# A change to a kernel

A Trainium2 kernel in raw Bass. Each change is traced through the code before it is run; then its result is given, and at the end why.

## The inputs

From the reference program:

~~~python
D_MODEL = 1024
BATCH = 1
SEQ = 256
DEPTH = 1
D_MIX = D_MODEL
HEAD_DIM = 64
D_ATTN = D_MIX // 2
N_Q_HEADS = D_ATTN // HEAD_DIM
N_KV_HEADS = 2
Q_PER_KV = N_Q_HEADS // N_KV_HEADS
WINDOW = 128
BLOCK = WINDOW
D_SSM = D_MIX - D_ATTN
SSM_GROUP = 16
N_SSM_GROUPS = D_SSM // SSM_GROUP
STATE = 64
D_KV = N_KV_HEADS * HEAD_DIM
D_IN = D_ATTN + 2 * D_KV + D_SSM
D_FF = ((8 * D_MODEL // 3 + 127) // 128) * 128
N_MOD = 9
EPS = 1e-6
DEPTH_2 = 2
RMS_EPS = 1e-6
D_FF_2 = 2816
MACARON_WEIGHT = 0.5
N_EVEN = (DEPTH_2 + 1) // 2
N_ODD = DEPTH_2 // 2
POOL_WIDTH = D_MODEL // 2
POOL_GROUPS = 4
POOL_GROUP_DIM = POOL_WIDTH // POOL_GROUPS
POOL_WINDOWS = (2, 4, 8, 16)
HYENA_WIDTH = D_MODEL // 2
HYENA_ORDER = 2
HYENA_SHORT_CONV = 3
HYENA_POS_DIM = 33
HYENA_FILTER_HIDDEN = 64
HYENA_FAST_DECAY_PCT = 0.3
HYENA_SLOW_DECAY_PCT = 1.5
HYENA_DECAY_TARGET = 1e-2
EVEN_IN_WIDTH = POOL_WIDTH + (HYENA_ORDER + 1) * HYENA_WIDTH
EVEN_OUT_WIDTH = POOL_WIDTH + HYENA_WIDTH
def setup_inputs(seed=0):
    out = dict(first_inputs(seed))
    for name, value in second_inputs(seed + 1).items():
        if name != "x":
            out[name + "_2"] = value
    return out
def setup_inputs(seed=0):
    import zlib
    import numpy as np
    out = dict(_drawn_inputs(seed))
    spreads = {}
    factors = {'g_pre_ff1': 3.622,
     'g_post_ff1': 4.798,
     'ssm_a_re': 8.0,
     'ssm_log_step': 2.886,
     'ssm_b_re': 3.159,
     'ssm_b_im': 3.277,
     'ssm_c_re': 3.066,
     'ssm_c_im': 3.217,
     'ssm_b_glu': 8.0,
     'g_attn_out': 2.694,
     'g_ssm_out': 3.086,
     'g_pre_ff2': 3.872,
     'g_post_ff2': 5.959,
     'pool_scale_2': 3.084,
     'mla_q_norm_g_2': 8.0,
     'mla_kv_norm_g_2': 8.0}
    for name, (base, spread) in spreads.items():
        noise = np.random.default_rng([zlib.crc32(name.encode()), seed]).standard_normal(out[name].shape)
        drawn = base * np.exp(spread * noise) if base else spread * noise
        out[name] = __import__('jax').numpy.asarray(drawn.astype(out[name].dtype))
    for name, factor in factors.items():
        out[name] = (out[name] * factor).astype(out[name].dtype)
    return out
~~~

## The kernel

This version passes the check below. Parts that the changes do not touch are left out, as marked.

~~~python
import math
from contextlib import ExitStack
import numpy as np
import concourse.bass as bass
from concourse import mybir
F32 = mybir.dt.float32
F32R = mybir.dt.float32r
I32 = mybir.dt.int32
ALU = mybir.AluOpType
ACT = mybir.ActivationFunctionType
AX = mybir.AxisListType
P = 128
D = 1024
KT = D // P
SEQ = 256
MT = SEQ // P
# ... lines 17 to 19 left out
RING = 6
# ... lines 21 to 26 left out
ADA_RING = 5
ADA_MIDDLE = (2, 3, 4, 6, 7)
ADA_FIRST = 2 * KT
# ... lines 30 to 43 left out
COLS = {}
# ... lines 45 to 59 left out
def build_program(nc, panels, ada, cols, rows, sinks, ssm_mats, skip, tables, pool_mats, rope, near,
                  pool_w, decay, mlp_w, feats, x_in, out, spectrum, last_stage):
    ctx = ExitStack()
    with ctx:
# ... lines 64 to 67 left out
        X = sb("X", [P, MT, D])
# ... lines 69 to 76 left out
        ident = sb("ident", [P, P])
        ones = sb("ones", [P, P])
        mods = sb("mods", [P, 6, KT])
# ... lines 80 to 84 left out
        def region(at, *shape):
            size = int(np.prod(shape))
            assert at + size <= ARENA, (at, shape)
            v = arena[:, at:at + size]
            if len(shape) == 2:
                return v.rearrange("p (a b) -> p a b", b=shape[1])
            if len(shape) == 3:
                return v.rearrange("p (a b c) -> p a b c", b=shape[1], c=shape[2])
            return v
        gated_sum = region(0, MT, D)
# ... lines 95 to 101 stand in the diff
        ada_ring = region(6144, ADA_RING, D)
        gate_row = region(11264, D)
# ... lines 104 to 115 left out
        def col(name, i=0, n=1):
            at, _ = COLS[name]
            return C[:, at + i:at + i + n]
        bank = [ctx.enter_context(nc.psum_tensor(f"bank{i}", [P, 512], F32)) for i in range(8)]
        raw_loaded = [sem(f"raw_loaded{i}") for i in range(RING)]
        ada_loaded = [sem(f"ada_loaded{i}") for i in range(ADA_RING)]
# ... lines 122 to 124 left out
        ada_used = sem("ada_used")
# ... lines 126 to 138 left out
        def split_hi(act, g0, i=0):
            slot = g0 % RING
            act.wait_ge(raw_loaded[slot], 16 * (g0 // RING + 1) + 16 * i)
            if g0 >= RING:
                act.wait_ge(panel_used, g0 - (RING - 1) + RING * i)
            act.activation(w_hi[:, slot, :], raw[:, slot, :], ACT.Copy).then_inc(hi_ready, 1)
        def split_lo(dve, g0, i=0):
            slot = g0 % RING
# ... lines 147 to 149 left out
        def act_panels(act, first, n):
            for g in range(first, min(first + n, TOTAL)):
                split_hi(act, g)
# ... lines 153 to 161 left out
        def channel_product(pe, out_ap, g0, i=0, k_tiles=KT, at=0, k0=0, used=True, norm=None):
            slot = g0 % RING
# ... lines 164 to 174 left out
        def token_quarter(pe, g0, q, xh, xl, start, stop):
            slot, m, w = g0 % RING, q // 2, quarter(q)
# ... lines 177 to 206 left out
        diag_done = sem("diag_done")
        turned = sem("turned")
# ... lines 209 to 213 left out
        diag = sb("diag", [P, MT, P])
# ... lines 215 to 225 left out
        def norm_scalars(n):
            if n in (0, 1, 2):
                return pre_scale[:, n, :], mods[:, 2 * n, :]
            at, _ = COLS["norm_g"]
            return C[:, at + (n - 3) * KT:at + (n - 2) * KT], None
        def mean_square(act, q, source, at):
            return act.activation(squares[:, q, :], source, ACT.Square, scale=D ** -0.5,
                                  accum_out=stat[:, at + q:at + q + 1])
        def quarter(q):
# ... lines 235 to 241 stand in the diff
                    act.wait_ge(x_done, 4 * (n - 1) + i + 1)
                mean_square(act, q, X[:, q // 2, quarter(q)], SS).then_inc(square_done, 1)
        def turned_out(n, k):
            b, half = (4 + k % 4, k // 4) if plain(n) else (4 + k // 2, k % 2)
            return bank[b][:, half * SEQ:(half + 1) * SEQ]
        def of_channel(n, k):
            return KT * n + (k if plain(n) else k | 1) + 1
        def norm_act_rest(act, n):
            sc, sh = norm_scalars(n)
            for k in range(KT):
                act.wait_ge(turned, of_channel(n, k))
                act.activation(h_hi[:, k, :], turned_out(n, k), ACT.Identity, scale=sc[:, k:k + 1],
                               bias=0.0 if sh is None else sh[:, k:k + 1]).then_inc(h_hi_done, 1)
# ... lines 255 to 268 left out
        def row_act(act, n):
            act.wait_ge(row_product, rows_before(n) + 1)
            act.activation(rstd_row[:, :], row_bank(n)[:, 0:SEQ], ACT.Copy).then_inc(row_done, 1)
        def row_bank(n):
            return bank[3 if STAGES[n][0] == "ffn" else 6]
        def row_pe(pe, n):
            pe.wait_ge(diag_done, 2 * n + 2)
# ... lines 276 to 283 left out
        def diag_dve(dve, n):
            for m in range(MT):
                dve.wait_ge(rstd_done, 2 * n + m + 1)
                dve.tensor_scalar(diag[:, m, :], ident[:, :], stat[:, RS + m:RS + m + 1], None,
                                  ALU.mult).then_inc(diag_done, 1)
        def half_dve(dve, order):
            order(dve.tensor_scalar(stat[:, HALF_RS:HALF_RS + 2], stat[:, RS:RS + 2], 0.5, None, ALU.mult))
        def low_dve(dve, n, order, lo=0, hi=KT):
            sc, sh = norm_scalars(n)
            for k in range(lo, hi):
                dve.wait_ge(h_hi_done, of_channel(n, k))
                ps = turned_out(n, k)
                hi_part = h_hi[:, k, :].bitcast(F32)
                if sh is None:
# ... lines 298 to 305 left out
            return 4 * (n - 1) + by_quarter(n - 1).index(2 * m + half) + 1
        def turn_pe(pe, n, k, m):
# ... lines 308 to 313 stand in the diff
                    pe.wait_ge(x_done, added(n, 0, m))
                    for k in range(4):
# ... lines 316 to 318 left out
                for k in range(4):
                    pe.wait_ge(h_lo_done, KT * n + k + 1)
                    first(k)
# ... lines 322 to 324 left out
                for k in range(4, KT):
                    pe.wait_ge(h_lo_done, KT * n + k + 1)
# ... lines 327 to 339 stand in the diff
        silu_done = sem("silu_done")
        hidden_done = sem("hidden_done")
# ... lines 342 to 355 left out
        def ffn_pe(pe, n):
# ... lines 357 to 378 left out
            def tiles(lo, hi):
                with pe.Fori(lo, hi) as i:
                    up(2, i)
# ... lines 382 to 389 stand in the diff
                near_map_pe(pe)
                tiles(4, 5)
# ... lines 392 to 411 left out
        def ffn_act(act, n):
            base, s0, at = FIRST[("ffn", n)], FT * n, STAGES.index(("ffn", n))
            def hidden(f, i=0):
                if plain(at):
                    act.wait_ge(gate_scaled, gates_before(n) + f + 1 + 2 * i)
                    act.activation(ffn_buf[:, f % 2, :], gate_buf[:, f % 2, :],
                                   ACT.Silu).then_inc(silu_done, 1)
                else:
                    act.wait_ge(panel_used, base + (3 * f + 1 if f else 2) + RING * i)
                    act.activation(ffn_buf[:, f % 2, :], gate_out(at, f), ACT.Silu).then_inc(silu_done, 1)
                act.wait_ge(hidden_done, s0 + f + 1 + 2 * i)
                act.activation(f_hi[:, f % 2, :], ffn_buf[:, 2 + f % 2, :],
                               ACT.Copy).then_inc(f_hi_done, 1)
# ... lines 425 to 454 left out
        def ffn_dve(dve, n, order):
# ... lines 456 to 476 left out
            def tiles(lo, hi, middle=False, late=False):
                with dve.Fori(lo, hi) as i:
                    for f in (2, 3):
# ... lines 480 to 485 left out
                        elif late and f == 3:
                            hidden(f, i, between=lambda: ada_add_late(dve, i))
# ... lines 488 to 493 stand in the diff
            if n == 0:
# ... lines 495 to 548 left out
        def boundary_dve(dve, kind, n, at, order):
# ... lines 550 to 560 left out
            if plain(at + 1):
# ... lines 562 to 564 left out
                diag_dve(dve, at + 1)
# ... lines 566 to 568 left out
        c_ready = sem("c_ready")
        x_loaded = sem("x_loaded")
        small_loaded = sem("small_loaded")
# ... lines 572 to 576 left out
        column_sums = sem("column_sums")
        mods_done = sem("mods_done")
        gate_sums = sem("gate_sums")
        c_act = stat[:, 16:16 + KT]
        def ada_multiply_add(dve, a, dst, src, c):
# ... lines 582 to 595 stand in the diff
            dve.wait_ge(gate_1_loaded, 16 * (ADA_RING if k < ADA_RING else KT))
            ada_multiply_add(dve, ADA_GATE_1 + k, acc_gate_1, ada_ring[:, slot, :], c_act[:, k:k + 1])
        def ada_add_middle(dve, c, i):
            a = ADA_FIRST + c
            slot = a % ADA_RING
            dve.wait_ge(ada_loaded[slot], 16 * (a // ADA_RING + 1) + 16 * i)
            c_k = c_act.rearrange("p (k o) -> p k o", o=1)[:, i, :]
            ada_multiply_add(dve, a + ADA_RING * i, acc[:, c, :], ada_ring[:, slot, :], c_k)
        def ada_add_late(dve, i):
            dve.wait_ge(late_loaded, 16 + 16 * i)
            c = c_act.rearrange("p (k o) -> p k o", o=1)
            ada_multiply_add(dve, ADA_GATE_2 + i, acc_gate_2, late_panel, c[:, i, :])
        def sum_columns(pe, part, to, at):
            mm = None
            for k in range(KT):
# ... lines 611 to 625 stand in the diff
        def gate_pe(pe, r, part, banks, second_wait=None):
            pe.wait_ge(ada_used, (ADA_GATE_1, ADA_GATE_2, ADA_GATE_2 + KT)[r])
# ... lines 628 to 639 left out
        def ada_middle_pe(pe):
            pe.wait_ge(ada_used, ADA_GATE_1)
            pe.wait_ge(map_evacuated, INPUT_MAP)
            for j in range(4):
# ... lines 644 to 650 stand in the diff
            order(dve.scalar_tensor_tensor(out=pre_scale[:, 1, :], in0=mods[:, 3, :], scalar=1.0,
                                           in1=col("g_pre", 8, 8), op0=ALU.add, op1=ALU.mult))
            dve.scalar_tensor_tensor(out=pre_scale[:, 2, :], in0=mods[:, 5, :], scalar=1.0,
                                     in1=col("g_pre", 16, 8), op0=ALU.add,
                                     op1=ALU.mult).then_inc(mods_done, 1)
            gate_dve(dve, 0, (7, 6), order)
        def start_gate(pool, order, dst, r):
            order(pool.memset(dst, 0.0))
            pool.dma_start(dst[0:1, :], rows[r:r + 1, :]).then_inc(acc_ready, 16)
        def load_gain(pool, r):
            pool.dma_start(gate_row, rows[3 + r:4 + r, :].partition_broadcast(P)).then_inc(
                gain_loaded, 16)
        def ada_middle_pool(pool, order):
            pool.wait_ge(h_lo_done, KT)
            order(pool.memset(acc[:, 1:, :], 0.0))
            start_gate(pool, order, acc[:, 0, :], 0)
        def load_gate_1(pool, lo, hi):
            for k in range(lo, hi):
                a = ADA_GATE_1 + k
                pool.wait_ge(ada_used, a - (ADA_RING - 1))
                pool.dma_start(ada_ring[:, a % ADA_RING, :], ada[a]).then_inc(gate_1_loaded, 16)
# ... lines 672 to 676 left out
        def gate_2_pool(pool, order):
# ... lines 678 to 680 left out
            with pool.Fori(0, KT) as i:
                pool.wait_ge(ada_used, ADA_GATE_2 + i)
# ... lines 683 to 695 left out
        def round_off(dve, order, arg, k, turns, hi, lo):
            order(dve.tensor_scalar(k, arg, turns, MAGIC, ALU.mult, ALU.add))
# ... lines 698 to 711 stand in the diff
            order(dve.tensor_tensor(pr(XR), pr(DT), col("a_re", 0, 16), ALU.mult))
            order(dve.tensor_tensor(pr(YI), pr(DT), col("a_im", 0, 16), ALU.mult))
            round_off(dve, order, pr(YI), pr(T1), 1.0 / TWO_PI, TWO_PI_HI, TWO_PI_LO)
            dve.tensor_scalar(pr(YI), pr(YI), PI_BELOW, -PI_BELOW, ALU.min,
                              ALU.max).then_inc(angles_ready, 1)
        def params_rest_dve(dve, order):
            dve.wait_ge(angles_done, 3)
            order(dve.tensor_scalar(pr(REC), pr(TANH), -1.0, 1.0, ALU.mult, ALU.add))
            order(dve.reciprocal(pr(REC), pr(REC)))
            order(dve.scalar_tensor_tensor(out=pr(RAD), in0=pr(TANH), scalar=1.0, in1=pr(REC),
                                           op0=ALU.add, op1=ALU.mult))
            order(dve.scalar_tensor_tensor(out=pr(EM1), in0=pr(TANH), scalar=2.0, in1=pr(REC),
                                           op0=ALU.mult, op1=ALU.mult))
            order(dve.scalar_tensor_tensor(out=pr(COSM1), in0=pr(SINH), scalar=-2.0, in1=pr(SINH),
                                           op0=ALU.mult, op1=ALU.mult))
            order(dve.tensor_scalar(pr(COS), pr(COSM1), 1.0, None, ALU.add))
            order(dve.tensor_tensor(pr(LR), pr(EM1), pr(COS), ALU.mult))
            order(dve.tensor_tensor(pr(LR), pr(LR), pr(COSM1), ALU.add))
            order(dve.tensor_tensor(pr(LI), pr(RAD), pr(SIN), ALU.mult))
            are, aim = col("a_re", 0, 16), col("a_im", 0, 16)
            order(dve.tensor_tensor(pr(T0), are, are, ALU.mult))
            order(dve.tensor_tensor(pr(T1), aim, aim, ALU.mult))
            order(dve.tensor_tensor(pr(INV), pr(T0), pr(T1), ALU.add))
            order(dve.reciprocal(pr(INV), pr(INV)))
            order(dve.tensor_tensor(pr(T0), pr(LR), are, ALU.mult))
            order(dve.tensor_tensor(pr(T1), pr(LI), aim, ALU.mult))
            order(dve.tensor_tensor(pr(T0), pr(T0), pr(T1), ALU.add))
            order(dve.tensor_tensor(pr(CR), pr(T0), pr(INV), ALU.mult))
            order(dve.tensor_tensor(pr(T0), pr(LI), are, ALU.mult))
            order(dve.tensor_tensor(pr(T1), pr(LR), aim, ALU.mult))
            order(dve.tensor_tensor(pr(T0), pr(T0), pr(T1), ALU.subtract))
            dve.tensor_tensor(pr(CI), pr(T0), pr(INV), ALU.mult).then_inc(params_done, 1)
        def params_act(act):
            act.wait_ge(angles_ready, 1)
            act.activation(pr(SIN), pr(YI), ACT.Sin).then_inc(angles_done, 1)
            act.activation(pr(SINH), pr(YI), ACT.Sin, scale=0.5).then_inc(angles_done, 1)
        def params_rest_act(act):
            act.activation(pr(TANH), pr(XR), ACT.Tanh, scale=0.5).then_inc(angles_done, 1)
# ... lines 750 to 763 left out
        def tables_pool(pool, order):
            pool.wait_ge(params_done, 1)
            pool.wait_ge(spectrum_stored, 32)
# ... lines 767 to 815 left out
        def widen_act(act, to, source, j):
            for part in range(2):
                for g in range(2):
                    out = to[:, part, :, :].rearrange("p s (j g c) -> p s j g c", g=2, c=16)[:, :, :, g, :]
                    name = "minus_mask_n" if part and j else "mask_n"
                    act.activation(out, source[part].rearrange("p s (j c) -> p s j c", c=16), ACT.Copy,
                                   scale=col(name, g)).then_inc(map_evacuated, 1)
# ... lines 823 to 851 left out
        def input_map_act(act, part):
            for r in range(4):
                n = 4 * part + r
                act.wait_ge(map_in_psum, n + 2)
                act.activation(input_map[:, part, 4 * r:4 * r + 4, :].rearrange("p s n -> p (s n)"),
                               bank[6 + n % 2][:, :], ACT.Copy).then_inc(map_evacuated, 1)
# ... lines 858 to 860 left out
        spec_loaded = sem("spec_loaded")
        decay_loaded = sem("decay_loaded")
# ... lines 863 to 866 left out
        decay_done = sem("decay_done")
        taps_done = sem("taps_done")
        tap_squares = sem("tap_squares")
        tap_sums = sem("tap_sums")
        filter_sums = sem("filter_sums")
# ... lines 872 to 875 left out
        spec_done = sem("spec_done")
        spectrum_stored = sem("spectrum_stored")
        dft = region(11264, 2, 2, SEQ)
        filter_out = region(14336, 2048)
        taps = region(16384, 4, 512)
        decays = region(18432, MT, 1024)
# ... lines 882 to 900 stand in the diff
                if layer:
# ... lines 902 to 933 stand in the diff
                                        col("sin_freq", layer)[0:64, :], ALU.add, ALU.mult))
# ... lines 935 to 948 stand in the diff
                    dve.wait_ge(taps_product, 4 * o + q + 1)
                    dve.wait_ge(decay_done, 2 * o + m + 1)
                    if o:
# ... lines 952 to 1011 stand in the diff
                if o:
# ... lines 1013 to 1016 left out
            def add_squares(o):
                pool.wait_ge(tap_squares, 4 * o + 4)
                order(pool.tensor_tensor(tap_sq[0], tap_sq[0], tap_sq[1], ALU.add))
                order(pool.tensor_tensor(tap_sq[2], tap_sq[2], tap_sq[3], ALU.add))
                pool.tensor_tensor(tap_sq[0], tap_sq[0], tap_sq[2], ALU.add).then_inc(squares_added, 1)
            def store(o):
                pool.wait_ge(spec_done, 4 * o + 4)
                pool.dma_start(spectrum[o], spec[:, :, :]).then_inc(spectrum_stored, 16)
            even(0)
            add_squares(0)
            even(1)
# ... lines 1028 to 1033 stand in the diff
                pool.tensor_tensor(f, f, stat[:, MINUS_HALF:MINUS_HALF + 4], ALU.pow).then_inc(filter_scaled, 1)
        u_t = region(4096, 4, SEQ)
# ... lines 1036 to 1232 left out
        def mix1_act(act, order):
# ... lines 1234 to 1246 left out
            act.activation(v_tok[:, :, :].rearrange("p m c -> p (m c)"), bank[4][:, 0:SEQ],
                           ACT.Copy).then_inc(v_ready, 1)
# ... lines 1249 to 1256 left out
            for b in range(2):
                act.activation(h_hi[:, 4 + 2 * b:6 + 2 * b, :], y32[:, 2 * b:2 * b + 2, :],
                               ACT.Copy).then_inc(y_hi, 1)
# ... lines 1260 to 1269 left out
            for head in range(8):
# ... lines 1271 to 1273 left out
                act.activation(p_turned[:, head % 2, :], bank[4 + head % 2][:, 0:384],
                               ACT.Copy).then_inc(p_evac, 1)
# ... lines 1276 to 1279 left out
            for n in range(4):
                act.wait_ge(panel_used, M1 + 11 + n // 2)
                act.activation(gate_in[:, n, :], bank[6 + n // 2][:, (n % 2) * SEQ:(n % 2 + 1) * SEQ],
                               ACT.Sigmoid, bias=col("b_glu", n)).then_inc(sig_done, 1)
            for k in range(4):
                act.wait_ge(attn_turned, k // 2 + 1)
                act.activation(h32[:, k, :], bank[4 + k // 2][:, (k % 2) * SEQ:(k % 2 + 1) * SEQ],
                               ACT.Copy, scale=col("g_attn", k)).then_inc(m_evac, 1)
            for b in range(2):
                act.wait_ge(m_evac, 2 * b + 2)
                act.activation(h_hi[:, 2 * b:2 * b + 2, :], h32[:, 2 * b:2 * b + 2, :],
                               ACT.Copy).then_inc(m_hi, 1)
# ... lines 1292 to 1296 left out
            for b in range(2, 4):
                act.wait_ge(m_evac, 2 * b + 2)
                act.activation(h_hi[:, 2 * b:2 * b + 2, :], h32[:, 2 * b:2 * b + 2, :],
                               ACT.Copy).then_inc(m_hi, 1)
# ... lines 1301 to 1304 left out
        def mix1_pool(pool, order):
            gate_1_pool(pool, order)
            pool.dma_start(sink_row, sinks.partition_broadcast(P)).then_inc(near_loaded, 16)
# ... lines 1308 to 1359 left out
        def mix1_dve(dve, order):
# ... lines 1361 to 1365 left out
            dve.wait_ge(ada_used, ADA_GATE_2)
# ... lines 1367 to 1572 left out
        def mix2_act(act, order):
# ... lines 1574 to 1586 left out
            def bias(o):
                for c in range(4):
                    act.wait_ge(*((z_done, c + 1) if o else (conv_done, c + 1)))
                    act.activation(z_bias[:, c, :], conv[:, c, :], ACT.Copy,
                                   scale=col("bias", 4 * o + c)).then_inc(z_biased, 1)
# ... lines 1592 to 1598 left out
            for j in range(12):
                split_hi(act, M2 + 7 + j)
                centre(j)
                if j == 4:
                    for b in range(2):
                        act.wait_ge(averages_done, b + 1)
                        act.activation(averaged[:, 2 * b:2 * b + 2, :].rearrange("p g t -> p (g t)"),
                                       bank[6 + b][:, :], ACT.Copy).then_inc(averages_evac, 1)
# ... lines 1607 to 1610 left out
                if j == 9:
                    for g in range(4):
                        act.wait_ge(grouped_done, g // 2 + 1)
                        act.activation(h32[:, g, :], bank[6 + g // 2][:, (g % 2) * SEQ:(g % 2 + 1) * SEQ],
                                       ACT.Copy, scale=col("pool_scale", g)).then_inc(m2_evac, 1)
# ... lines 1616 to 1626 left out
        def mix2_dve(dve, order):
# ... lines 1628 to 1631 left out
            def taps_of(j):
                dve.wait_ge(conv_centre, j + 1)
                tile = (j + 8) % 12
                src, dst = part[:, j % 2, :], conv[:, j, :]
# ... lines 1636 to 1841 left out
        def mix3_act(act, order):
# ... lines 1843 to 1848 left out
            for n in range(3):
                act.activation(latent_g[:, n, :], bank[n // 2][:, SEQ * (n % 2):SEQ * (n % 2) + SEQ],
                               ACT.Copy, scale=col("q_g", n) if n < 2 else col("kv_g")).then_inc(
# ... lines 1852 to 1854 left out
            act.activation(h_hi[:, 0:3, :], latent[:, :, :], ACT.Copy).then_inc(latent_hi, 1)
            act_panels(act, M3 + 6, 4)
            for b in range(4):
                act.wait_ge(panel_used, M3 + 5 + b // 2)
                order(act.activation(by_head(q_rows, b, 0), of_bank(b, 0), ACT.Copy))
                act.activation(by_head(q_rows, b, 1), of_bank(b, 1), ACT.Copy).then_inc(q_evac, 1)
# ... lines 1861 to 1870 left out
            for half in range(2):
                act.activation(values[:, 0, 512 * half:512 * half + 512], bank[half][:, :],
                               ACT.Copy).then_inc(kv_act, 1)
# ... lines 1874 to 1885 left out
            for b in range(4):
                act.wait_ge(attended_turned, b + 1)
                act.activation(h_hi[:, 2 * b:2 * b + 2, :].rearrange("p k t -> p (k t)"),
                               bank[4 + b][:, :], ACT.Copy).then_inc(m3_hi, 1)
# ... lines 1890 to 1980 left out
        final_row = region(13824, D)
        final = region(0, MT, D)
        @block.sync
        def _(sp):
            def load_panel(g0, i=0):
                slot = g0 % RING
                if g0 >= RING:
                    sp.wait_ge(lo_ready, g0 - (RING - 1) + RING * i)
                sp.dma_start(raw[:, slot, :], panels[g0 + RING * i]).then_inc(raw_loaded[slot], 16)
            def load_ada(a, i=0):
                slot = a % ADA_RING
                if a >= ADA_RING:
# ... lines 1993 to 1998 stand in the diff
            for g in range(8):
                load_panel(g)
            with sp.Fori(0, KT) as i:
                for half, chunks in enumerate(((0, 1), (2, 3, 4))):
                    for j in range(3):
                        load_panel(8 + 3 * half + j, i)
                    for c in chunks:
                        load_ada(ADA_FIRST + c, i)
            done, total = 8 + KT * RING, min(last_panel(*stages[-1]) + 3, TOTAL)
            turns = (total - done) // RING
            if turns:
                with sp.Fori(0, turns) as i:
# ... lines 2011 to 2015 left out
        def _(pool):
            order = Order(pool, pool_order)
            pool.memset(ones[:, :], 1.0).then_inc(const_ready, 1)
            pool.memset(stat[:, MINUS_HALF:MINUS_HALF + 4], -0.5).then_inc(const_ready, 1)
# ... lines 2020 to 2026 stand in the diff
                if kind == "mix1":
# ... lines 2028 to 2039 left out
                if at == 7:
                    pool.dma_start(final_row, rows[6:7, :].partition_broadcast(P)).then_inc(final_loaded, 16)
# ... lines 2042 to 2044 left out
            pool.wait_ge(out_stored, 32)
# ... lines 2046 to 2064 stand in the diff
                elif kind == "mix1":
                    mix1_act(act, order)
# ... lines 2067 to 2071 left out
                    add_act(act, kind, n, at)
                norm_act(act, at + 1)
# ... lines 2074 to 2092 stand in the diff
                    ffn_dve(dve, n, order)
                elif kind == "mix1":
# ... lines 2095 to 2102 left out
            for m in range(MT):
                dve.wait_ge(rstd_done, 2 * last + m + 1)
                dve.scalar_tensor_tensor(out=final[:, m, :], in0=X[:, m, :],
                                         scalar=stat[:, RS + m:RS + m + 1], in1=final_row[:, :],
                                         op0=ALU.mult, op1=ALU.mult).then_inc(final_done, 1)
# ... lines 2108 to 2116 stand in the diff
                elif kind == "mix1":
                    mix1_pe(pe)
# ... lines 2119 to 2123 left out
def stream_of_panels(a):
# ... lines 2125 to 2129 left out
    def ffn(gate, up, down):
        g, u, d = columns(gate), columns(up), down.reshape(FT, P, D)
        order = [g[0], u[0]]
# ... lines 2133 to 2188 left out
    for (name, v), (key, (_, n)) in zip(parts, COLS.items()):
        assert name == key and v.shape == (P, n), (name, v.shape, n)
    return np.concatenate([v for _, v in parts], 1)
def shape_constants():
# ... lines 2193 to 2197 left out
    for w in (2, 4, 8, 16):
        lo = np.clip(t - w // 2, 0, SEQ)
        hi = np.clip(t - w // 2 + w, 0, SEQ)
# ... lines 2201 to 2220 left out
def lay_out(a):
# ... lines 2222 to 2225 left out
    b_ada = a["b_ada"].reshape(9, D)
# ... lines 2227 to 2232 left out
    mlp_w = np.zeros((64, 2240), np.float32)
# ... lines 2234 to 2258 left out
~~~

## The check

Each version is built for the chip and then run in the instruction-level simulator with its race detector on. The run must end, and the outputs must be finite and agree with the reference within bounds. A version can fail by a data race, a semaphore race, a deadlock, NaN or inf, wrong values, a read of memory that it has not written, or a refusal by the build. The simulator fills memory that was never written with NaN and refuses most reads of bytes that still belong to an earlier tile. The race detector takes semaphore waits and drains, with what follows from them, as order. Queue order serves between TensorE's matmuls and transposes, except in the row-tile case below; on another engine it does not order a compute instruction's write after an earlier compute instruction's read, whatever the distance. It also counts as data races, when nothing orders them, two engines on one PSUM bank and 32-partition quadrant, reads included; two matmuls from different row tiles of one tiling mode into one bank and quadrant; and two Pool instructions in which different Q7 cores both read or both write the same 16 partitions, the cores being counted from each operand's start partition. A wait on an engine's compute instruction covers its earlier compute instructions. Most reads of SBUF or PSUM bytes last written under another tensor's name are refused, padding included.

## Change 1, to the kernel above

~~~diff
--- before.py
+++ after.py
@@ -95,7 +95,6 @@
         h32 = region(2048, KT, SEQ)
         squares = region(2048, 4, 512)
         acc = region(0, len(ADA_MIDDLE), D)
-        acc0 = region(4096, 2, D)
         acc_gate_1 = region(0, D)
         acc_gate_2 = region(4096, D)
         late_panel = region(5120, D)
@@ -235,7 +234,7 @@
             return slice((q % 2) * 512, (q % 2) * 512 + 512)
         def norm_act_squares(act, n, lo=0, hi=4):
             if n == 0:
-                act.wait_ge(x_loaded, 16)
+                act.wait_ge(x_loaded, 32)
             for i in range(lo, hi):
                 q = by_quarter(n - 1)[i]
                 if n:
@@ -308,6 +307,14 @@
             tr = pe.transpose(turned_out(n, k)[:, m * P:(m + 1) * P], X[:, m, k * P:(k + 1) * P], ident[:, :])
             if m == MT - 1:
                 tr.then_inc(turned, 1)
+        def norm_turn_pe(pe, n):
+            for m in range(MT):
+                pe.wait_ge(diag_done, 2 * n + m + 1)
+                for k in range(KT):
+                    mm = pe.matmul(turned_out(n, k)[:, m * P:(m + 1) * P], X[:, m, k * P:(k + 1) * P],
+                                   diag[:, m, :], start=True, stop=True)
+                    if m == MT - 1:
+                        mm.then_inc(turned, 1)
         def norm_pe(pe, n, first):
             if plain(n):
                 for m in range(MT):
@@ -327,13 +334,8 @@
                     first(k)
                 row_pe(pe, n)
                 return
-            for m in range(MT):
-                pe.wait_ge(diag_done, 2 * n + m + 1)
-                for k in range(KT):
-                    mm = pe.matmul(turned_out(n, k)[:, m * P:(m + 1) * P], X[:, m, k * P:(k + 1) * P],
-                                   diag[:, m, :], start=True, stop=True)
-                    if m == MT - 1:
-                        mm.then_inc(turned, 1)
+            if n:
+                norm_turn_pe(pe, n)
             for k in range(KT):
                 pe.wait_ge(h_lo_done, KT * n + k + 1)
                 first(k)
@@ -382,8 +384,14 @@
                     down(1, i)
                     up(3, i)
                     down(2, i)
+            if n == 0:
+                pe.wait_ge(spec_done, 8)
             norm_pe(pe, at, first_up)
+            if n == 0:
+                filter_sums_pe(pe, 1)
             up(1)
+            if n == 0:
+                pe.wait_ge(filter_sums, 1)
             down(0, start=True)
             if n == 0:
                 tiles(0, 4)
@@ -488,6 +496,9 @@
                         else:
                             hidden(f, i)
             dve_panels(dve, base + 3, 2)
+            if n == 0:
+                params_rest_dve(dve, order)
+                filter_sums_dve(dve)
             hidden(0)
             dve_panels(dve, base + 5, 3)
             hidden(1)
@@ -582,14 +593,6 @@
             dve.wait_ge(ada_used, a)
             dve.scalar_tensor_tensor(out=dst, in0=src, scalar=c, in1=dst, op0=ALU.mult,
                                      op1=ALU.add).then_inc(ada_used, 1)
-        def ada_add(dve, a, dst):
-            slot, k = a % ADA_RING, a % KT
-            dve.wait_ge(ada_loaded[slot], 16 * (a // ADA_RING + 1))
-            if k == 0:
-                dve.tensor_scalar(dst, ada_ring[:, slot, :], c_act[:, 0:1], None,
-                                  ALU.mult).then_inc(ada_used, 1)
-            else:
-                ada_multiply_add(dve, a, dst, ada_ring[:, slot, :], c_act[:, k:k + 1])
         def ada_add_gate_1(dve, k):
             a = ADA_GATE_1 + k
             slot = a % ADA_RING
@@ -611,15 +614,24 @@
                 mm = pe.matmul(bank[to][:, at + k:at + k + 1], part[:, k * P:(k + 1) * P],
                                ones[:, 0:1], start=True, stop=True)
             return mm
-        def ada_first_pe(pe):
-            for c in range(2):
-                pe.wait_ge(ada_used, 8 * c + 8)
-                sum_columns(pe, acc0[:, c, :], 7, 8 * c).then_inc(column_sums, 1)
+        def ada_first_pe(pe, lo, hi):
+            for a in range(lo, hi):
+                slot, c, k = a % ADA_RING, a // KT, a % KT
+                pe.wait_ge(ada_loaded[slot], 16 * (a // ADA_RING + 1))
+                if a == 0:
+                    pe.wait_ge(c_ready, 1)
+                for j in range(KT):
+                    at = KT * (KT * c + j) + k
+                    mm = pe.matmul(bank[6][:, at:at + 1], ada_ring[:, slot, j * P:(j + 1) * P],
+                                   c_act[:, k:k + 1], start=True, stop=True)
+                mm.then_inc(ada_used, 1)
         def ada_first_dve(dve, order):
-            dve.wait_ge(column_sums, 2)
-            for j in range(2):
-                order(dve.tensor_tensor(mods[:, j, :], bank[7][:, 8 * j:8 * j + 8],
-                                        col("b_ada", 8 * j, 8), ALU.add))
+            dve.wait_ge(ada_used, ADA_FIRST)
+            order(dve.tensor_reduce(mods[:, 0:2, :].rearrange("p c j -> p (c j)"),
+                                    bank[6][:, 0:ADA_FIRST * KT].rearrange("p (n k) -> p n k", k=KT),
+                                    AX.X, ALU.add))
+            first = mods[:, 0:2, :].rearrange("p c j -> p (c j)")
+            order(dve.tensor_tensor(first, first, col("b_ada", 0, 16), ALU.add))
             dve.scalar_tensor_tensor(out=pre_scale[:, 0, :], in0=mods[:, 1, :], scalar=1.0,
                                      in1=col("g_pre", 0, 8), op0=ALU.add,
                                      op1=ALU.mult).then_inc(mods_done, 1)
@@ -644,7 +656,7 @@
                 sum_columns(pe, acc[:, 1 + j, :], 6, 8 * j).then_inc(column_sums, 1)
             gate_pe(pe, 0, acc[:, 0, :], (7, 6), second_wait=(mods_done, 2))
         def ada_middle_dve(dve, order):
-            dve.wait_ge(column_sums, 6)
+            dve.wait_ge(column_sums, 4)
             for j in range(4):
                 order(dve.tensor_tensor(mods[:, 2 + j, :], bank[6][:, 8 * j:8 * j + 8],
                                         col("b_ada", 8 * ADA_MIDDLE[1 + j], 8), ALU.add))
@@ -698,14 +710,16 @@
             order(dve.tensor_scalar(k, k, -MAGIC, None, ALU.add))
             order(dve.scalar_tensor_tensor(out=arg, in0=k, scalar=-hi, in1=arg, op0=ALU.mult, op1=ALU.add))
             order(dve.scalar_tensor_tensor(out=arg, in0=k, scalar=-lo, in1=arg, op0=ALU.mult, op1=ALU.add))
-        def params_dve(dve, order):
+        def params_dve_0(dve, order):
             order(dve.tensor_copy(pr(T0), col("log_step", 0, 16)))
             round_off(dve, order, pr(T0), pr(T1), 1.0 / math.log(2.0), LN2_HI, LN2_LO)
             order(dve.tensor_scalar(pr(T2), pr(T0), 1.0 / 40320, None, ALU.mult))
+        def params_dve_1(dve, order):
             for n in (7, 6, 5, 4, 3, 2, 1):
                 order(dve.scalar_tensor_tensor(out=pr(T2), in0=pr(T2), scalar=1.0 / math.factorial(n),
                                                in1=pr(T0), op0=ALU.add, op1=ALU.mult))
             order(dve.tensor_scalar(pr(T1), pr(T1), -126.0, 127.0, ALU.max, ALU.min))
+        def params_dve_2(dve, order):
             order(dve.tensor_scalar(pr(DT).bitcast(I32), pr(T1), 127.0, 8388608.0, ALU.add, ALU.mult))
             order(dve.scalar_tensor_tensor(out=pr(DT), in0=pr(T2), scalar=1.0, in1=pr(DT),
                                            op0=ALU.add, op1=ALU.mult))
@@ -882,19 +896,22 @@
         eo = region(20480, 4, 512)
         spec = region(22528, 4, 512)
         filter_scale = stat[:, 48:56]
-        tap_sq = [region(at, 512) for at in (24576, 25088, 25600, 1024)]
-        decay_rows = region(0, 1024)
+        tap_sq = [region(at, 512) for at in (24576, 25088, 25600, 18432)]
+        decay_rows = region(0, 2, 1024)
+        later_decays = region(4096, MT, 1024)
         mlp = region(13312, 1024)
         feat_t, mlp_ws = mlp[0:33, 0:256], mlp[0:64, 256:448]
         mlp_h, mlp_k = mlp[0:64, 448:704], mlp[0:64, 704:960]
         def filter_sums_pe(pe, o):
             pe.wait_ge(squares_added, o + 1)
+            if o == 0:
+                pe.wait_ge(spec_done, 3)
             for c in range(4):
-                mm = pe.matmul(bank[6][:, 4 * o + c:4 * o + c + 1], tap_sq[0][:, c * P:(c + 1) * P],
+                mm = pe.matmul(bank[3][:, 4 * o + c:4 * o + c + 1], tap_sq[0][:, c * P:(c + 1) * P],
                                ones[:, 0:1], start=True, stop=True)
             mm.then_inc(tap_sums, 1)
         TAP_BANKS = ((0, 1, 2, 3), (4, 5, 7, 0))
-        SPEC_BANKS = (1, 2, 3, 0)
+        SPEC_BANKS = ((1, 2, 3, 0), (0, 1, 2, 0))
         def spectrum_pe(pe):
             pe.wait_ge(spec_loaded, 16 * 2)
             for layer in range(3):
@@ -902,32 +919,43 @@
                     pe.wait_ge(mlp_sin, layer)
                     pe.matmul(bank[7][0:64, 0:SEQ], mlp[0:64, 256 + 64 * layer:320 + 64 * layer],
                               mlp_h, start=True, stop=True).then_inc(mlp_product, 1)
+                    ada_first_pe(pe, 3 * layer - 1, 3 * layer + 2)
                 else:
                     pe.matmul(bank[7][0:64, 0:SEQ], mlp[0:33, 256:320], feat_t,
                               start=True, stop=True).then_inc(mlp_product, 1)
+                    ada_first_pe(pe, 0, 2)
             pe.wait_ge(mlp_sin, 3)
             pe.wait_ge(spec_loaded, 16 * 5)
             for o in range(2):
                 for q in range(4):
                     m, d = q // 2, q % 2
                     if (o, q) == (1, 3):
+                        ada_first_pe(pe, 10, 13)
                         pe.wait_ge(taps_done, 1)
                     pe.matmul(bank[TAP_BANKS[o][q]][:, :], mlp_h[:, m * P:(m + 1) * P],
                               filter_out[0:64, o * 1024 + d * 512:o * 1024 + d * 512 + 512],
                               start=True, stop=True).then_inc(taps_product, 1)
+                if o == 0:
+                    ada_first_pe(pe, 8, 10)
             for o in range(2):
-                if o:
-                    filter_sums_pe(pe, 0)
                 pe.wait_ge(even_odd, 4 * o + 4)
                 for q in range(4):
-                    pe.wait_ge(*((spec_done, q + 1) if o else (taps_done, (2, 3, 4, 8)[q])))
+                    pe.wait_ge(*((spec_done, (4, 4, 4, 5)[q]) if o else (taps_done, (2, 3, 4, 8)[q])))
                     f, s = q // 2, q % 2
                     for m in range(MT):
-                        mm = pe.matmul(bank[SPEC_BANKS[q]][:, :], dft[:, s, m, f * P:(f + 1) * P],
+                        mm = pe.matmul(bank[SPEC_BANKS[o][q]][:, :], dft[:, s, m, f * P:(f + 1) * P],
                                        eo[:, 2 * m + s, :], start=m == 0, stop=m == MT - 1)
                     mm.then_inc(spec_product, 1)
-            filter_sums_pe(pe, 1)
-        def spectrum_dve(dve, order, spare):
+                    if o == 0 and q:
+                        ada_first_pe(pe, 12 + q, 13 + q)
+                if o == 0:
+                    pe.wait_ge(taps_done, 8)
+                    pe.wait_ge(mods_done, 1)
+                    norm_turn_pe(pe, 0)
+                    filter_sums_pe(pe, 0)
+        def spectrum_dve(dve, order):
+            params = (params_dve_0, params_dve_1, params_dve_2)
+            params_dve_0(dve, order)
             for layer in range(3):
                 dve.wait_ge(mlp_product, layer + 1)
                 order(dve.tensor_scalar(mlp_h, bank[7][0:64, 0:SEQ], col("mlp_b", layer)[0:64, :],
@@ -935,14 +963,9 @@
                 round_off(dve, order, mlp_h, mlp_k, 1.0 / TWO_PI, TWO_PI_HI, TWO_PI_LO)
                 dve.tensor_scalar(mlp_h, mlp_h, PI_BELOW, -PI_BELOW, ALU.min,
                                   ALU.max).then_inc(mlp_arg, 1)
-                if layer == 0:
-                    params_dve(dve, order)
-                    dve.wait_ge(c_ready, 1)
-                else:
-                    spare()
-            params_rest_dve(dve, order)
-            for _ in range(3):
-                spare()
+                if layer < 2:
+                    params[layer + 1](dve, order)
+            diag_dve(dve, 0)
             for o in range(2):
                 for q in range(4):
                     m, d = q // 2, q % 2
@@ -952,60 +975,55 @@
                         dve.wait_ge(even_odd, 4)
                         dve.wait_ge(tap_squares, 4)
                     ins = dve.tensor_tensor(taps[:, q, :], bank[TAP_BANKS[o][q]][:, :],
-                                            decays[:, m, d * 512:d * 512 + 512], ALU.mult)
+                                            (later_decays if o else decays)[:, m, d * 512:d * 512 + 512], ALU.mult)
                     if q == 1:
                         order(ins)
                         ins = dve.memset(taps[0:1, 1, :], 0.0)
                     ins.then_inc(taps_done, 1)
-                    if q == 1:
-                        spare()
-                for _ in range(3 * o):
-                    spare()
                 dve.wait_ge(taps_done, 4 * o + 4)
                 if o:
+                    ada_first_dve(dve, order)
                     dve.wait_ge(spec_product, 4)
                 for m in range(MT):
                     dve.tensor_tensor(eo[:, 2 * m + 1, :], taps[:, 2 * m, :], taps[:, 2 * m + 1, :],
                                       ALU.subtract).then_inc(even_odd, 1)
-                for _ in range(3):
-                    spare()
         def filter_sums_dve(dve):
             dve.wait_ge(tap_sums, 2)
-            dve.tensor_copy(filter_scale, bank[6][:, 0:8]).then_inc(filter_sums, 1)
+            dve.tensor_copy(filter_scale, bank[3][:, 0:8]).then_inc(filter_sums, 1)
         def spectrum_act(act, order):
+            def magnitudes(o):
+                act.wait_ge(decay_loaded, 16 * (o + 1))
+                return act.activation(decay_rows[:, o, :], decay_rows[:, o, :], ACT.Abs)
             for layer in range(3):
                 act.wait_ge(mlp_arg, layer + 1)
                 then(act, act.activation(mlp_h, mlp_h, ACT.Sin), mlp_sin, layer + 1)
                 if layer == 0:
-                    params_act(act)
-            params_rest_act(act)
-            def decay_factors(o):
-                act.wait_ge(decay_loaded, 16 * (o + 1))
-                order(act.activation(decay_rows, decay_rows, ACT.Abs))
-                if o:
-                    act.wait_ge(taps_done, 4)
+                    magnitudes(0)
+                if layer == 1:
+                    order(magnitudes(1))
+            for o in range(2):
                 for m in range(MT):
                     at = COLS["neg_t"][0] + m
-                    act.activation(decays[:, m, :], decay_rows, ACT.Exp,
+                    act.activation((later_decays if o else decays)[:, m, :], decay_rows[:, o, :], ACT.Exp,
                                    scale=C[:, at:at + 1]).then_inc(decay_done, 1)
-            decay_factors(0)
-            act.wait_ge(decay_done, 2)
-            act.dma_start(decay_rows, decay[1:2, :].partition_broadcast(P)).then_inc(decay_loaded, 16)
-            for o in range(2):
-                if o:
-                    act.wait_ge(tap_sums, 1)
+            def squares_of(o):
                 for q in range(4):
-                    act.wait_ge(taps_done, 4 * o + q + 1)
+                    act.wait_ge(taps_done, 4 * o + q + 1 if q < 3 or o else 4)
                     act.activation(tap_sq[q], taps[:, q, :], ACT.Square).then_inc(tap_squares, 1)
-                if o == 0:
-                    decay_factors(1)
-            for o in range(2):
-                if o:
-                    act_panels(act, 0, 3)
-                    act.wait_ge(spectrum_stored, 16)
+            def copies(o):
                 for q in range(4):
                     act.wait_ge(spec_product, 4 * o + q + 1)
-                    act.activation(spec[:, q, :], bank[SPEC_BANKS[q]][:, :], ACT.Copy).then_inc(spec_done, 1)
+                    act.activation(spec[:, q, :], bank[SPEC_BANKS[o][q]][:, :], ACT.Copy).then_inc(spec_done, 1)
+            squares_of(0)
+            params_act(act)
+            params_rest_act(act)
+            copies(0)
+            act_panels(act, 0, 3)
+            norm_act_rest(act, 0)
+            act.wait_ge(tap_sums, 1)
+            squares_of(1)
+            act.wait_ge(spectrum_stored, 16)
+            copies(1)
         def spectrum_pool(pool, order):
             def even(o):
                 pool.wait_ge(taps_done, 4 * o + 4)
@@ -1028,6 +1046,7 @@
             store(0)
             add_squares(1)
             store(1)
+            ada_middle_pool(pool, order)
             pool.wait_ge(filter_sums, 1)
             for o in range(2):
                 f = filter_scale[:, 4 * o:4 * o + 4]
@@ -1993,6 +2012,9 @@
                     sp.wait_ge(ada_used, a - (ADA_RING - 1) + ADA_RING * i)
                 sp.dma_start(ada_ring[:, slot, :], ada[a + ADA_RING * i]).then_inc(ada_loaded[slot], 16)
             sp.dma_start(C[:, :], cols).then_inc(small_loaded, 16)
+            sp.dma_start(feat_t, feats).then_inc(spec_loaded, 16)
+            sp.dma_start(mlp_ws, mlp_w[:, 0:192]).then_inc(spec_loaded, 16)
+            sp.dma_start(ident[:, :], tables[0]).then_inc(x_loaded, 16)
             sp.dma_start(X[:, :, :], x_in.rearrange("(m p) d -> p m d", p=P)).then_inc(x_loaded, 16)
             for a in range(ADA_FIRST):
                 load_ada(a)
@@ -2020,7 +2042,6 @@
             pool.wait_ge(const_ready, 2)
             norm_pool(pool, 0, order)
             spectrum_pool(pool, order)
-            ada_middle_pool(pool, order)
             tables_pool(pool, order)
             load_gate_1(pool, 0, ADA_RING)
             for at, (kind, n) in enumerate(stages):
@@ -2046,19 +2067,17 @@
         @block.scalar
         def _(act):
             order = Order(act, act_order)
-            act.dma_start(ident[:, :], tables[0]).then_inc(small_loaded, 16)
-            act.dma_start(feat_t, feats).then_inc(spec_loaded, 16)
-            act.dma_start(mlp_ws, mlp_w[:, 0:192]).then_inc(spec_loaded, 16)
-            act.wait_ge(small_loaded, 32)
-            act.activation(c_act, col("c", 0, 8), ACT.Silu).then_inc(c_ready, 1)
+            for o in range(2):
+                act.dma_start(decay_rows[:, o, :], decay[o:o + 1, :].partition_broadcast(P)).then_inc(
+                    decay_loaded, 16)
             act.wait_ge(spec_loaded, 32)
             act.dma_start(filter_out[0:64, :], mlp_w[:, 192:2240]).then_inc(spec_loaded, 16)
             act.dma_start(dft[:, 0, :, :], pool_mats[4]).then_inc(spec_loaded, 16)
             act.dma_start(dft[:, 1, :, :], pool_mats[5]).then_inc(spec_loaded, 16)
-            act.dma_start(decay_rows, decay[0:1, :].partition_broadcast(P)).then_inc(decay_loaded, 16)
+            act.wait_ge(small_loaded, 16)
+            act.activation(c_act, col("c", 0, 8), ACT.Silu).then_inc(c_ready, 1)
             norm_act_squares(act, 0)
             spectrum_act(act, order)
-            norm_act_rest(act, 0)
             for at, (kind, n) in enumerate(stages):
                 if kind == "ffn":
                     ffn_act(act, n)
@@ -2074,19 +2093,9 @@
         @block.vector
         def _(dve):
             order = Order(dve, dve_order)
-            ada_next = iter(range(ADA_FIRST))
-            def spare():
-                a = next(ada_next, None)
-                if a is not None:
-                    ada_add(dve, a, acc0[:, a // KT, :])
-            dve.wait_ge(small_loaded, 32)
-            spectrum_dve(dve, order, spare)
-            for _ in range(ADA_FIRST):
-                spare()
+            dve.wait_ge(small_loaded, 16)
+            spectrum_dve(dve, order)
             dve_panels(dve, 0, 3)
-            filter_sums_dve(dve)
-            ada_first_dve(dve, order)
-            diag_dve(dve, 0)
             low_dve(dve, 0, order)
             for at, (kind, n) in enumerate(stages):
                 if kind == "ffn":
@@ -2108,9 +2117,8 @@
         @block.tensor
         def _(pe):
             pe.wait_ge(const_ready, 2)
-            pe.wait_ge(small_loaded, 32)
+            pe.wait_ge(small_loaded, 16)
             spectrum_pe(pe)
-            ada_first_pe(pe)
             for at, (kind, n) in enumerate(stages):
                 if kind == "ffn":
                     ffn_pe(pe, n)
~~~

### Trace

1. Hunks in order.
- `acc0` (arena 4096..6143) goes.
- The norm 0 squares wait `x_loaded` 32.
- `norm_turn_pe` is factored out and skipped in `norm_pe` for n = 0.
- `ffn_pe` n = 0 gains `spec_done` 8, `filter_sums_pe(pe, 1)` and a `filter_sums` 1 wait.
- `ffn_dve` n = 0 takes `params_rest_dve` and `filter_sums_dve`.
- `ada_add` goes; `ada_first_pe(lo, hi)` multiplies on PE into bank 6, and `ada_first_dve` reduces it.
- `column_sums` 6 becomes 4.
- `params_dve` is cut in three.
- `tap_sq[3]` moves to 18432, `decay_rows` becomes 0..2047, `later_decays` is 4096..6143, and filter sums move to bank 3 with two `SPEC_BANKS` rows.
- `spectrum_pe`, `spectrum_dve` and `spectrum_act` are reordered.
- `ada_middle_pool` moves before the `filter_sums` wait.
- SP takes `feat_t`, `mlp_ws` and `ident`; ACT issues both decay rows first; `small_loaded` becomes 16.

2. `x_loaded`: `ident` and `X` give 16 each, and the ACT wait is for 32, so both have landed. `diag_dve` reads `ident` behind `rstd_done`, which descends from `square_done`. PE reads `X` behind `diag_done`. The order carries through.

3. `small_loaded`: only `C` increments it now, so 16 is the complete count. Any waiter in lines left out is not visible.

4. PE ada chunks: layer 0 gives 0..1, layer 1 gives 2..4, layer 2 gives 5..7, after the o = 0 taps 8..9, before the (1,3) tap 10..12, then q = 1, 2, 3 give 13, 14, 15. Total 16 increments of `ada_used`. For a = 0, `at` = 8j; for a = 15 (c = 1, k = 7, j = 7), `at` = 8·15+7 = 127. The reduce reads columns 0..127 as 16 by 8 over k into `mods[:, 0:2, :]`, 16 values. Each matmul has `start=True` over one column; the Trainium skill's PSUM page says `first_mm` clears bits, not data, so earlier columns survive.

5. Can the ring stall? Chunk 5 needs `ada_used` 1, chunk 15 needs 11, and 13 have been used by the (1,3) tap. `c_ready` needs ACT past `spec_loaded` 32 and `small_loaded` 16, both fed by SP. No cycle. DVE no longer waits on `c_ready`, but its later reads of `c_act` come after `ada_used` 16, which PE reached after `c_ready`.

6. Bank 6: DVE reads after `ada_used` 16, and `norm_turn_pe(pe, 0)` writes banks 4..7 after `mods_done` 1. Banks 4, 5 and 7 held the o = 1 taps, read out by `taps_done` 8, which PE awaits first. Clear.

7. Bank 3: tap q = 3 of o = 0, then spectrum q = 2 behind `taps_done` 4, then filter sums behind `spec_done` 3. The o = 1 spectrum uses banks 0, 1, 2, 0: the first three wait `spec_done` 4, the last waits 5, when ACT has copied bank 0. Before `down(0, start=True)` PE waits `filter_sums` 1. Which banks `first_up` and `up(1)` use is left out.

8. Deadlock between DVE and PE: DVE reaches `ada_first_dve` after `taps_done` 8; PE's o = 0 q = 3 needs the same 8 and then emits chunk 15. DVE then waits `spec_product` 4, emitted before chunk 15. ACT: squares, parameters, `copies(0)`, panels, then `turned`, which PE supplies after `mods_done` and `diag_done` 2. `tap_sums` 1 needs `squares_added` 1 and `spec_done` 3, both earlier. `copies(1)` needs `spectrum_stored` 16 from `store(0)`, behind `spec_done` 4. Everything proceeds.

9. Arena: `tap_sq[3]` at 18432..18943 covers `decays[:, 0, 0:512]`, last read by tap q = 0 of o = 0, and its write waits `taps_done` 4. `later_decays` and `decay_rows` lie under `acc`, 0..5119; Pool clears `acc` after `h_lo_done` 8, which follows DVE's o = 1 taps and hence `decay_done` 4. `squares` at 2048..4095 touches neither. The second `squares_of` waits `tap_sums` 1, so the old `tap_sq` readers are done.

10. Parameters: `params[layer + 1]` runs 1 and 2, and `angles_ready` is raised before ACT's `params_act`. `angles_done` 3 comes after both ACT routines; `params_done` precedes the table work. `column_sums` loses two increments and its wait drops by two.

11. Decay rows. ACT now issues `for o in range(2): act.dma_start(decay_rows[:, o, :], ...).then_inc(decay_loaded, 16)`, both with nothing between. `magnitudes(0)` then does `act.wait_ge(decay_loaded, 16)` and an in-place Abs on row 0. Does 16 mean row 0 has landed? The total reaches 32, from two transfers in flight. The skill's DMA page says a transfer's increments come one by one from up to 16 engines, that completion is not FIFO per issuing engine, and that two in-flight DMAs sharing one semaphore can satisfy the first wait early. Row 1's sixteen, or a mixture such as 10 + 6, meets the wait.

12. Does another line close it? Between issue and wait stand `spec_loaded` 32, `small_loaded` 16, `x_loaded` 32, `mlp_arg` 1 and `mlp_sin` 1; none descends from a decay transfer. The removed code issued row 1 only after `act.wait_ge(decay_done, 2)`, itself behind the row 0 wait. That separation has gone. The later wait for 32 in `magnitudes(1)` is exact, but Abs of row 0 has already been issued, so it also lacks an order after row 0's write.

13. Do the other shared semaphores have the fault? `spec_loaded`: only two DMAs exist until ACT has passed 32, so 32 is unambiguous, and 80 is the full count. `x_loaded` waits for both. `spectrum_stored` 16 precedes `store(1)`, since that needs `spec_done` 8 from copies behind the wait.

14. In-place Abs of row 0 is not ordered by itself, but `order(magnitudes(1))` on the same engine covers it before the Exp reads.

15. Weighing: the reordering, banks and counts hold on the printed lines. The `decay_loaded` 16 wait is ambiguous on every schedule, as both DMAs are unordered and outstanding. It is met early, at layer 0 of the filter network. The data race on row 0 is its consequence. The forecast is a semaphore race on `decay_loaded`.

Verdict before the run: it fails with a semaphore race (chance of passing: 7 in 100).

### Result

The version failed with a semaphore race.

~~~text
SemaphoreRace: Activation (I-786) waits for semaphore $156 decay_loaded >= 16, which can be met by Activation (I-769) (incremented it to 16) and also by Activation (I-770) (incremented it to 32): on hardware the wait may pass after either.
~~~

## Why change 1 failed

Another version passed the same check. Against the failing version:

~~~diff
--- before.py
+++ after.py
@@ -896,7 +896,7 @@
         eo = region(20480, 4, 512)
         spec = region(22528, 4, 512)
         filter_scale = stat[:, 48:56]
-        tap_sq = [region(at, 512) for at in (24576, 25088, 25600, 18432)]
+        tap_sq = [region(at, 512) for at in (24576, 0, 512, 1024)]
         decay_rows = region(0, 2, 1024)
         later_decays = region(4096, MT, 1024)
         mlp = region(13312, 1024)
@@ -990,9 +990,14 @@
         def filter_sums_dve(dve):
             dve.wait_ge(tap_sums, 2)
             dve.tensor_copy(filter_scale, bank[3][:, 0:8]).then_inc(filter_sums, 1)
+        def load_decay(act, o):
+            act.dma_start(decay_rows[:, o, :], decay[o:o + 1, :].partition_broadcast(P)).then_inc(
+                decay_loaded, 16)
         def spectrum_act(act, order):
             def magnitudes(o):
                 act.wait_ge(decay_loaded, 16 * (o + 1))
+                if o == 0:
+                    load_decay(act, 1)
                 return act.activation(decay_rows[:, o, :], decay_rows[:, o, :], ACT.Abs)
             for layer in range(3):
                 act.wait_ge(mlp_arg, layer + 1)
@@ -1014,6 +1019,7 @@
                 for q in range(4):
                     act.wait_ge(spec_product, 4 * o + q + 1)
                     act.activation(spec[:, q, :], bank[SPEC_BANKS[o][q]][:, :], ACT.Copy).then_inc(spec_done, 1)
+            act.wait_ge(decay_done, 4)
             squares_of(0)
             params_act(act)
             params_rest_act(act)
@@ -2067,9 +2073,7 @@
         @block.scalar
         def _(act):
             order = Order(act, act_order)
-            for o in range(2):
-                act.dma_start(decay_rows[:, o, :], decay[o:o + 1, :].partition_broadcast(P)).then_inc(
-                    decay_loaded, 16)
+            load_decay(act, 0)
             act.wait_ge(spec_loaded, 32)
             act.dma_start(filter_out[0:64, :], mlp_w[:, 192:2240]).then_inc(spec_loaded, 16)
             act.dma_start(dft[:, 0, :, :], pool_mats[4]).then_inc(spec_loaded, 16)
~~~

ACT issued both decay rows back to back: `for o in range(2):` around `act.dma_start(decay_rows[:, o, :], ...)`, each adding 16 to `decay_loaded` (I-769 to 16, I-770 to 32). At layer 0, `magnitudes(0)` waits `act.wait_ge(decay_loaded, 16 * (o + 1))`, which is 16 (I-786), and takes Abs of row 0 in place. With 32 increments in flight, some from each transfer can meet 16 while row 0 is incomplete. The intervening waits on `spec_loaded`, `small_loaded`, `x_loaded`, `mlp_arg` and `mlp_sin` follow from no decay transfer. The earlier kernel issued row 1 only after `act.wait_ge(decay_done, 2)`, which came after its wait for row 0.

The repair is a cure. ACT starts with `load_decay(act, 0)` alone, and `load_decay(act, 1)` comes after the wait for 16, so only row 0 can meet it. Row 1 has a separate destination and its own wait for 32. The passing version also moves `tap_sq[1]`, `tap_sq[2]` and `tap_sq[3]` to 0, 512 and 1024, over the decay rows, and adds `act.wait_ge(decay_done, 4)` before `squares_of(0)`, so that the Exp reads of those rows are done first; the message does not concern this move.

The rule comes from the message, and the Trainium skill's DMA page supports it: only the full count means landed, completion is not FIFO per issuing engine, and two transfers sharing a semaphore can pass the first wait early. A chip could therefore be harmed: Abs could read row 0 before it has landed, or the late write could overwrite its result. Whether that happens at this timing is not run.

The trace in hindsight. The forecast was right, and by the true cause. Steps 11 and 12 decided it: two transfers outstanding on `decay_loaded`, a wait for 16, and no other line between that orders them; the message names that wait and both increments. A false step: 9 says "`later_decays` and `decay_rows` lie under `acc`, 0..5119", but `later_decays` is 4096..6143, so 5120..6143 lies outside `acc`, at `late_panel`. The verdict does not depend on it. Step 14 rests on the left-out `Order` helper, and step 7 leaves open the banks of `first_up` and `up(1)`. Step 9 checks `tap_sq[3]` only against `decays` and does not check 25088 and 25600. The passing version keeps the bank plan, the PE chunks and the parameter split, so the check accepted these; it does not keep the failing version's places for `tap_sq[1]` to `tap_sq[3]`, so no run shows that those were sound.

To carry over. When a change issues a second DMA on the same semaphore before the first one's wait, check that each wait below the total can be met only by the transfer whose data it guards; issue order on one engine does not establish that.
